# A change to a kernel

A Trainium2 kernel in raw Bass. Each change is traced through the code before it is run; then its result is given, and at the end why.

## The inputs

From the reference program:

~~~python
D_MODEL = 1024
BATCH = 1
SEQ = 512
DEPTH = 1
DEC_BATCH = 8
DEC_SEQ = 8
PAST_LEN = 2048
PAGE_SIZE = 128
SSM_WIDTH = D_MODEL // 2
SSM_GROUP = 16
SSM_GROUPS = SSM_WIDTH // SSM_GROUP
SSM_STATE = 64
DT_MIN = 0.001
DT_MAX = 0.1
SWA_HEADS = 8
SWA_KV_HEADS = 2
SWA_REP = SWA_HEADS // SWA_KV_HEADS
SWA_HEAD_DIM = 64
SWA_WIDTH = SWA_HEADS * SWA_HEAD_DIM
SWA_KV_WIDTH = SWA_KV_HEADS * SWA_HEAD_DIM
WINDOW = 128
REL_BUCKETS = 32
REL_MAX_DIST = 128
MEM_TOKENS = 256
MEM_HEADS = 4
MEM_HEAD_DIM = 128
MEM_WIDTH = MEM_HEADS * MEM_HEAD_DIM
N_BRANCHES = 3
IN_SPLITS = (SSM_WIDTH, SWA_WIDTH, SWA_KV_WIDTH, SWA_KV_WIDTH, MEM_WIDTH)
IN_COLS = sum(IN_SPLITS) + N_BRANCHES * D_MODEL
N_EXPERT_GROUPS = 4
EXPERTS_PER_GROUP = 8
N_EXPERTS = N_EXPERT_GROUPS * EXPERTS_PER_GROUP
TOP_K_IN_GROUP = 2
D_EXPERT = D_MODEL // 4
EPS = 1e-6
NEG_INF = -1e30
kernel_name = 'hybrid_s5_swa_sink_memx_hmoe_step'
~~~

The reference program's inputs, by name, type and shape:

~~~text
x_prompt: float32 [1, 512, 1024]
x_sample: float32 [8, 8, 1024]
cache_swa_k: float32 [1, 8, 128, 2, 64]
cache_swa_v: float32 [1, 8, 128, 2, 64]
state_ssm_re: float32 [1, 8, 32, 64]
state_ssm_im: float32 [1, 8, 32, 64]
cache_mem_k: float32 [1, 8, 256, 4, 128]
cache_mem_v: float32 [1, 8, 256, 4, 128]
mem_prompt: float32 [1, 256, 1024]
norm1_g: float32 [1, 1024]
w_in: float32 [1, 1024, 4864]
lam_re: float32 [1, 32, 64]
lam_im: float32 [1, 32, 64]
log_dt: float32 [1, 32]
bm_re: float32 [1, 32, 64, 16]
bm_im: float32 [1, 32, 64, 16]
cm_re: float32 [1, 32, 16, 64]
cm_im: float32 [1, 32, 16, 64]
d_skip: float32 [1, 512]
w_glu: float32 [1, 512, 512]
b_glu: float32 [1, 512]
sinks: float32 [1, 8]
rel_table: float32 [32, 8]
mem_norm_g: float32 [1, 1024]
w_mem_kv: float32 [1, 1024, 1024]
w_br_ssm: float32 [1, 512, 1024]
w_br_swa: float32 [1, 512, 1024]
w_br_mem: float32 [1, 512, 1024]
w_out: float32 [1, 1024, 1024]
norm2_g: float32 [1, 1024]
w_rg: float32 [1, 1024, 4]
b_rg: float32 [1, 4]
w_rexp: float32 [1, 1024, 32]
b_rexp: float32 [1, 32]
w_e_gate: float32 [1, 32, 1024, 256]
w_e_up: float32 [1, 32, 1024, 256]
w_e_down: float32 [1, 32, 256, 1024]
final_norm_g: float32 [1024]
~~~

## The kernel

This version passes the check below. Parts that the changes do not touch are left out, as marked.

~~~python
from contextlib import ExitStack
import concourse.bass as bass
from concourse import mybir
F32 = mybir.dt.float32
U32 = mybir.dt.uint32
I32 = mybir.dt.int32
ALU = mybir.AluOpType
ACT = mybir.ActivationFunctionType
AX = mybir.AxisListType.X
P = 128
D = 1024
KT = D // P
NP_, NB, NQ = 512, 8, 8
T = NP_ + NB * NQ
TT = 5
ROWS = [128, 128, 128, 128, 64]
TH = T // 2
G, CH, ST = 32, 16, 64
L = 8
NC = T // L
PC = NP_ // L
MEM, MH = 256, 4
MEM_SCALE = float(128) ** -0.5
SWA_SCALE = 0.125
NE, DE = 32, 256
PAIRS = 2 * T
RB = 64
OVER = 20
BLK = NE + OVER
NPAIR, NPAIR_ALL = NE // 2, BLK // 2
# ... lines 31 to 34 left out
EPS = 1e-6
# ... lines 36 to 40 left out
O_Z = 17408
O_O = 19712
O_H = O_Z
O_Q = 24320
# ... lines 45 to 48 left out
O_ID = 31360
O_ONE = 31488
O_SM = 31616
O_PW = 32640
O_A = 34368
# ... lines 54 to 60 left out
S_ST = 896
A_VT, A_Y, A_UC, A_TAIL = O_A, O_A + 4096, O_A + 8704, O_A + 12800
A_US = A_TAIL
A_KS = A_TAIL + 2560
A_S = A_TAIL
SLOTS = PC + NB + 1 + NB
# ... lines 67 to 76 stand in the diff
M_X2T = O_X + 2048
M_G2, M_GF, M_WR, M_BR = O_TH, O_TH + 1024, O_TH + 2048, O_TH + 2336
M_R = O_TH + 2372
M_XG, M_XGT = 22528, 24576
M_THE, M_HID, M_HT, M_YO = 26624, 27136, 27648, 28160
M_IDX = 30208
M_JUNK = O_PW
# ... lines 84 to 107 left out
R_NB, R_RA, R_OB, R_FL, R_OV = _take(96), _take(10), _take(10), _take(10), _take(10)
R_W0, R_W1, R_SS, R_EPS = _take(TT), _take(TT), _take(16), _take(1)
R_RH, R_EV, R_TB = _take(256), _take(128), _take(64)
R_BV, R_CNT = R_LG, R_TM
assert 10 * OVER <= 36 * TT + 8 * TT
assert _at[0] <= O_Z
def plan_jobs():
    jobs = ["ssq"] + [f"u{t}" for t in range(TT)] + [f"kv{t}" for t in range(TT)] + ["kT"]
# ... lines 116 to 119 left out
    jobs += [f"Z{i}" for i in range(4)] + ["ssqm"] + [f"mm{i}" for i in range(4)] + ["kmT"]
    jobs += [f"G{m}" for m in range(4)]
    n = len(UNITS)
    jobs += ["S0"]
# ... lines 124 to 129 stand in the diff
    for t in range(TT):
        jobs += [f"w0{t}"] + ([f"rk{t - 2}"] if t >= 2 else []) + [f"w1{t}"]
        jobs += ([f"x2T{t - 1}"] if t >= 1 else []) + ([f"tb{t - 2}"] if t >= 2 else [])
        jobs += [f"w2{t}"] + ([f"lg{t - 1}"] if t >= 1 else []) + [f"w3{t}"]
    jobs += [f"rk{TT - 2}", f"x2T{TT - 1}", f"tb{TT - 2}", f"lg{TT - 1}", f"rk{TT - 1}", f"tb{TT - 1}", "cnt"]
    return {j: i for i, j in enumerate(jobs)}
EARLY = 4
PIECES = [f"c{d}" for d in range(8)] + [f"g{j}{h}" for j in range(EARLY, EARLY + 3) for h in "ab"]
# ... lines 138 to 144 stand in the diff
def piece_block(piece):
# ... lines 146 to 153 stand in the diff
    u_d = nc.dram_tensor("u_rows", [T, 512], F32)
    k_d = nc.dram_tensor("k_pad", [G, CH, 240], F32)
    kvs_d = nc.dram_tensor("kv_sample", [64, 256], F32)
    x2_d = nc.dram_tensor("xn2_rows", [T, D], F32)
    y_d = nc.dram_tensor("expert_rows", [PAIRS, D], F32)
    def regions(name, dtype):
        tensors = []
        with ExitStack() as stack:
            for i, (start, end) in enumerate(REGIONS):
                tensors.append(stack.enter_context(nc.sbuf_tensor(f"{name}{i}", [P, end - start], dtype)))
        return tensors
    sb = regions("sb", F32)
    with ExitStack() as ctx:
        def sem(name):
            return ctx.enter_context(nc.semaphore(name))
        ps = [ctx.enter_context(nc.psum_tensor(f"ps{i}", [P, 1024], F32)) for i in range(4)]
        def view(tensors, off, dims, p0=0, pn=P):
# ... lines 171 to 175 left out
        def at(off, *dims, p0=0, pn=P):
            return view(sb, off, dims, p0, pn)
        def pat(i, off, *dims, p0=0, pn=P):
            return bass.AP(ps[i], p0 * 1024 + off, [[1024, pn]] + [[s, n] for s, n in dims])
        ident = at(O_ID, (1, 128))
        ps_ready = sem("ps_ready")
        ps_free = [sem(f"ps_free{i}") for i in range(4)]
        vec_step, act_step, pool_step = sem("vec_step"), sem("act_step"), sem("pool_step")
        w_ready = [sem(f"w_ready{i}") for i in range(RING)]
        w_used = sem("w_used")
        ld = {n: sem("ld_" + n) for n in ("small", "ssm", "xT0", "xT1", "const", "h0", "memT", "bias", "samp", "svn", "uc", "T",
                                          "x", "rows", "wr")}
        x_sq, ones_set, xn_ready = sem("x_sq"), sem("ones_set"), sem("xn_ready")
        u_sb, kv_sb, kT_sb, q_sb = sem("u_sb"), sem("kv_sb"), sem("kT_sb"), sem("q_sb")
        u_out, kvs_out, kz_out = sem("u_out"), sem("kvs_out"), sem("kz_out")
        exp_ssm, trig, ang_ready, par_ready = sem("exp_ssm"), sem("trig"), sem("ang_ready"), sem("par_ready")
        zero_set, y_built, vt_built = sem("zero_set"), sem("y_built"), sem("vt_built")
        ks_sb, vt_sb, ug_sb, b_sb = sem("ks_sb"), sem("vt_sb"), sem("ug_sb"), sem("b_sb")
        scan, scanned = sem("scan"), sem("scanned")
# ... lines 195 to 210 stand in the diff
        ew_ready = [sem(f"ew_ready{i}") for i in range(NSLOT)]
        ew_used = sem("ew_used")
        xg_ready = [sem(f"xg_ready{i}") for i in range(2)]
# ... lines 214 to 220 stand in the diff
            return J[job] % 4
        def filled(eng, job):
            eng.wait_ge(ps_ready, J[job] + 1)
        def free_count(job):
# ... lines 225 to 233 left out
        class Chain:
            def __init__(self, eng, step):
                self.eng, self.step, self.count, self.last = eng, step, {}, None
            def do(self, ins, to=None, value=None):
                to = self.step if to is None else to
                ins.then_inc(to, 1)
                self.count[id(to)] = self.count.get(id(to), 0) + 1
                self.last = (to, self.count[id(to)] if value is None else value)
            def free(self, ins, job):
                self.do(ins, ps_free[pair(job)], free_count(job))
            def settle(self):
                self.eng.wait_ge(*self.last)
        @block.sync
        def _(sp):
            sp.wait_ge(ld["xT1"], 16)
            for s in range(RING):
                sp.dma_start(at(O_W + s * WB, (1, WB)), wstream[s]).then_inc(w_ready[s], 16)
            with sp.Fori(1, NBLOCKS // RING) as r:
                for s in range(RING):
                    sp.wait_ge(w_used, r * RING + (s + 1 - RING))
                    sp.dma_start(at(O_W + s * WB, (1, WB)), wstream[r * RING + s]).then_inc(w_ready[s], 16)
            for b in range(NBLOCKS // RING * RING, NBLOCKS):
                sp.wait_ge(w_used, b + 1 - RING)
                sp.dma_start(at(O_W + (b % RING) * WB, (1, WB)), wstream[b]).then_inc(w_ready[b % RING], 16)
            def chunk(n, e):
                kind, i, h, x = CHUNKS[n]
                o = 4096 if kind == "d" else 2048 * h
                sp.dma_start(at(SLOTS_E[n % NSLOT], (1, 2048)), wexp[e, :, o:o + 2048]).then_inc(ew_ready[n % NSLOT], 16)
            filled(sp, f"O{len(UNITS) - 1}")
            sp.wait_ge(out_st, 16 * 7)
            sp.wait_ge(o_sb, len(UNITS))
            for n in range(9):
                chunk(n, 2 * CHUNKS[n][1] + CHUNKS[n][3])
            for n in range(9, 13):
                sp.wait_ge(w_used, NBLOCKS - 12 + n)
                chunk(n, 2 * CHUNKS[n][1] + CHUNKS[n][3])
            filled(sp, f"lg{TT - 1}")
            sp.wait_ge(x2_out[0], 48)
            sp.wait_ge(x2_out[1], 32)
            for n in range(13, N_MAIN):
                wait_pos(sp, ew_used, n + 1 - NSLOT)
                chunk(n, 2 * CHUNKS[n][1] + CHUNKS[n][3])
            with sp.If(overflow(sp) > 0):
                for n in range(N_MAIN, len(CHUNKS)):
                    j = 2 * (CHUNKS[n][1] - NPAIR) + CHUNKS[n][3]
# ... lines 279 to 284 stand in the diff
            def take(job):
                if J[job] >= 4:
                    pe.wait_ge(ps_free[pair(job)], J[job] // 4)
            def weights():
# ... lines 289 to 292 left out
            owed = []
            def signed(ins):
                if owed:
                    ins.then_inc(*owed.pop(0))
                return ins
            def mm(*a, **kw):
                return signed(nc.tensor.matmul(*a, **kw))
            def turn_tile(*a):
                return signed(nc.tensor.transpose(*a))
# ... lines 302 to 398 left out
            for i in range(4):
                take(f"Y{i}")
                for n in range(8):
                    g = 8 * i + n
                    dst = pat(pair(f"Y{i}"), n * 128, (1, 128), pn=NC)
# ... lines 404 to 426 left out
            for i in range(4):
# ... lines 428 to 431 left out
                last.then_inc(ps_ready, 1)
# ... lines 433 to 439 left out
            last.then_inc(ps_ready, 1)
            pe.wait_ge(z_sb, 4)
            w = weights()
            for m in range(4):
                columns(f"G{m}", w + m * 128, 512, O_Z, 4).then_inc(ps_ready, 1)
            owed.append((w_used, 1))
            def scores(n):
# ... lines 447 to 449 left out
                if kind == "w":
                    k0, kn = (a - 1, 256) if a else (0, 128)
                    for m in range(4):
                        last = mm(pat(p, m * 256, (1, kn)), at(O_Q + m * T + a * 128, (1, 128), p0=64 * b, pn=64),
                                  at(O_KT + k0 * 128, (1, kn), p0=64 * b, pn=64), start=True, stop=True)
                elif kind == "m":
                    for h in range(MH):
                        last = mm(pat(p, h * 256, (1, MEM)), at(O_QM + h * T + a * 128, (1, 128)),
# ... lines 458 to 485 stand in the diff
                take(f"T{n}")
                p = pair(f"T{n}")
                sc = A_SC + (n % 2) * 1024
                if kind in "wm":
# ... lines 490 to 501 left out
                last.then_inc(ps_ready, 1)
            def outputs(n):
# ... lines 504 to 507 left out
                pt = A_PT + (n % 2) * 1024
# ... lines 509 to 514 left out
                elif kind == "m":
                    for h in range(MH):
                        for kb in range(2):
                            last = mm(pat(p, h * 128, (1, 128)), at(A_MKV + kb * 1024 + 512 + h * 128, (1, 128)),
                                      at(pt + kb * 512 + h * 128, (1, 128)), start=(kb == 0), stop=(kb == 1))
                elif kind == "ws":
# ... lines 521 to 546 stand in the diff
            pe.wait_ge(kmT_sb, 1)
            pe.wait_ge(mkv_sb, 4)
            n_units = len(UNITS)
            held, pieces_left = {}, list(PIECES)
            def piece(name):
# ... lines 552 to 555 left out
                if kind == "g":
                    half = "ab".index(name[-1])
                    take(name)
                    for kt in range(KT):
                        last = mm(pat(pair(name), 0, (1, TH)), at(w + (n % 2) * 128 + kt * 256, (1, 128)),
                                  at(O_X + kt * T + half * TH, (1, TH)), start=(kt == 0), stop=(kt == KT - 1))
                else:
                    src = {"c": O_Z, "p": O_O + n // 8 * 2304}[kind]
# ... lines 564 to 570 stand in the diff
                last.then_inc(ps_ready, 1)
                pieces_left.pop(0)
                done = 0
# ... lines 574 to 580 left out
            scores(0)
            for n in range(n_units + 1):
                if n + 1 < n_units:
# ... lines 584 to 589 stand in the diff
                    turn(n)
            for q in pieces_at(n_units + 1):
                piece(q)
            pe.wait_ge(gate_used, 16)
            def turn_norm(t):
# ... lines 595 to 600 left out
                last.then_inc(ps_ready, 1)
            def logits(t):
# ... lines 603 to 608 left out
                last.then_inc(ps_ready, 1)
            def ranks(t):
# ... lines 611 to 613 left out
                dst = pat(pair(f"rk{t}"), 0, (1, 32), pn=R)
# ... lines 615 to 728 left out
        def _(act):
            c = Chain(act, act_step)
            fn = nc.scalar.activation
# ... lines 732 to 745 left out
            def root(ap):
                roots[0] += 1
                act.wait_ge(ms_ready, roots[0])
                fn(ap, ap, ACT.Sqrt).then_inc(root_ready, 1)
            root(at(O_RS, (1, T)))
            def copy_out(job, dst, src, to, **kw):
                filled(act, job)
                c.free(fn(dst, src, ACT.Copy, **kw), job)
                act.wait_ge(*c.last)
                act.sem_inc(to, 1)
# ... lines 756 to 779 left out
            def early_gate(j):
                job = f"g{j}"
                filled(act, job)
                c.free(fn(at(O_UG + j * T, (TH, 2), (1, TH)), pat(pair(job), 0, (512, 2), (1, TH)), ACT.Tanh, scale=0.5), job)
            for i in range(4):
# ... lines 785 to 787 left out
                fn(at(A_GL + (i % 2) * 1024, (1, 1024), pn=NC), at(A_GL + (i % 2) * 1024, (1, 1024), pn=NC), ACT.Tanh,
                   scale=0.7978845608028654).then_inc(gelu_th, 1)
# ... lines 790 to 792 left out
            act.sem_inc(gate_sb, EARLY)
            for i in range(4):
# ... lines 795 to 803 left out
                act.sem_inc(z_sb, 1)
            act.wait_ge(ld["memT"], 16)
            fn(at(A_MV, (1, KT * MEM)), at(A_MK, (1, KT * MEM)), ACT.Square).then_inc(memsq, 1)
# ... lines 807 to 811 left out
            for m in range(4):
                filled(act, f"G{m}")
                c.free(fn(at(A_THG + m * T, (TH, 2), (1, TH)), pat(pair(f"G{m}"), 0, (512, 2), (1, TH)), ACT.Tanh, scale=0.5,
                          bias=at(O_SM + S_BG + m, (1, 1))), f"G{m}")
# ... lines 816 to 822 stand in the diff
                sc = A_SC + (n % 2) * 1024
                if n >= 2:
                    filled(act, f"T{n - 2}")
                if kind in ("w", "ws"):
                    keys = 136 if kind == "ws" else (256 if a else 128)
                    for m in range(4):
                        fn(at(sc + m * 256, (1, keys)), at(sc + m * 256, (1, keys)), ACT.Exp,
                           bias=at(stat(n, 1) + m, (1, 1)), accum_out=at(stat(n, 3) + m, (1, 1)))
                    fn(at(stat(n, 4), (1, 4)), at(stat(n, 2), (1, 4)), ACT.Exp).then_inc(exp_ready, 1)
                else:
                    for m in range(4 if kind == "m" else 1):
                        ins = fn(at(sc + m * 256, (1, 256)), pat(pair(f"S{n}"), m * 256, (1, 256)), ACT.Exp, scale=MEM_SCALE,
                                 bias=at(stat(n, 1) + m, (1, 1)), accum_out=at(stat(n, 3) + m, (1, 1)))
# ... lines 836 to 838 left out
            def turned(n):
# ... lines 840 to 843 left out
                p, pt = pair(f"T{n}"), A_PT + (n % 2) * 1024
# ... lines 845 to 852 left out
                act.sem_inc(pt_ready, 1)
            def output(n):
                kind, a, b = UNITS[n]
                filled(act, f"O{n}")
                p = pair(f"O{n}")
                if kind == "w":
# ... lines 859 to 875 stand in the diff
                if j >= EARLY + 3:
                    act.wait_ge(gate_used, j - 2)
                c.free(fn(at(gate_slot(j) + half * TH, (1, TH)), pat(pair(name), 0, (1, TH)), ACT.Tanh, scale=0.5), name)
                if half:
                    act.wait_ge(*c.last)
                    act.sem_inc(gate_sb, 1)
            n_units = len(UNITS)
            exponentials(0)
# ... lines 884 to 890 stand in the diff
                        gate_half(q)
                if n < n_units:
                    turned(n)
# ... lines 894 to 900 left out
            for t in range(TT):
# ... lines 902 to 905 left out
                ss = at(R_SS + t, (1, 1), pn=R)
                fn(at(M_JUNK, (1, D), pn=R), at(O_H + t * D, (1, D), pn=R), ACT.Square, accum_out=ss).then_inc(ss2, 1)
                act.wait_ge(ss2, t + 1)
                fn(ss, ss, ACT.Sqrt, scale=1.0 / D, bias=at(R_EPS, (1, 1), pn=R)).then_inc(rt_ready, 1)
            copy_x2T(TT - 1)
            act.wait_ge(gate_d, 1)
            fn(at(R_GE, (1, 20)), at(R_GE, (1, 20)), ACT.Exp).then_inc(gate_e, 1)
            fn(at(R_ED, (1, 5)), at(R_ED, (1, 5)), ACT.Exp).then_inc(gate_e, 1)
            def rows_turned(i):
                act.wait_ge(xt_ps, i + 1)
                wait_pos(act, gu_ps, i - 1)
                fn(at(M_XGT + (i % 2) * 1024, (1, 1024)), pat(0, 0, (1, 1024)), ACT.Copy).then_inc(xT_sb, 1)
            def hidden_turned(i):
                act.wait_ge(hT_ps, i + 1)
                wait_pos(act, y_ps, i - 1)
                fn(at(M_HT + (i % 2) * 256, (1, 256)), pat(2, 0, (1, 256)), ACT.Copy).then_inc(hT_sb, 1)
# ... lines 922 to 932 left out
                    if i < i1 - 1:
                        rows_turned(i + 1)
                hidden_turned(i1 - 1)
# ... lines 936 to 953 stand in the diff
            v = nc.vector
            def sm(k, n=32, p0=0, pn=P):
                return at(O_SM + S_T + 32 * k, (1, n), p0=p0, pn=pn)
            def op(ins, settle=True):
                c.do(ins)
                if settle:
                    c.settle()
            roots = [0]
            def inverse(ap):
                c.settle()
                dve.sem_inc(ms_ready, 1)
                roots[0] += 1
                dve.wait_ge(root_ready, roots[0])
                op(v.reciprocal(ap, ap))
            v.memset(at(O_ONE, (1, 128)), 1.0).then_inc(ones_set, 1)
            v.memset(at(A_ZERO, (1, 112)), 0.0).then_inc(zero_set, 1)
            dve.wait_ge(ld["small"], 16)
# ... lines 971 to 986 left out
            for kt in range(KT):
                ins = v.scalar_tensor_tensor(at(O_X + kt * T, (1, T)), at(O_X + kt * T, (1, T)),
# ... lines 989 to 1047 left out
            for hf in range(2):
                dims = ((144, 16), (CH, 9), (1, CH))
                g0 = 16 * hf
                dst = at(A_Y + g0 * 144, *dims)
# ... lines 1052 to 1055 left out
                ins = v.tensor_tensor(at(A_Y + g0 * 144, (1, 2304)), at(A_Y + g0 * 144, (1, 2304)), at(tmp, (1, 2304)), ALU.add)
# ... lines 1057 to 1061 left out
            for hf in range(2):
# ... lines 1063 to 1068 left out
                ins = v.tensor_tensor(at(O_O + g0 * 128, (1, 2048)), at(O_O + g0 * 128, (1, 2048)), at(tmp, (1, 2048)), ALU.add)
# ... lines 1070 to 1122 left out
            CS = SLOTS * G
            def advance(src, dst, k):
# ... lines 1125 to 1130 left out
                for comp, term in ((0, 3), (1, 2)):
                    part = at(A_S + comp * CS + dst, (1, G))
# ... lines 1133 to 1138 left out
            for n in range(NB):
                src, dst = (64 + n) * G, (73 + n) * G
# ... lines 1141 to 1147 left out
            dve.sem_inc(scanned, 1)
# ... lines 1149 to 1168 left out
            for kt in range(KT):
                ins = v.scalar_tensor_tensor(at(A_MK + kt * MEM, (1, MEM)), at(A_MK + kt * MEM, (1, MEM)),
                                             at(O_SM + S_GM + kt, (1, 1)), at(O_RS, (1, MEM)), ALU.mult, ALU.mult)
                c.do(ins, memn if kt == KT - 1 else None)
            dve.wait_ge(thg_sb, 1)
            ins = v.scalar_tensor_tensor(at(O_Z, (1, 4 * T)), at(A_THG, (1, 4 * T)), 1.0, at(O_Z, (1, 4 * T)), ALU.add, ALU.mult)
# ... lines 1175 to 1181 stand in the diff
                if n >= 2:
                    filled(dve, f"T{n - 2}")
                p, sc = pair(f"S{n}"), A_SC + (n % 2) * 1024
                if kind in ("w", "ws"):
                    if kind == "w":
                        keys, k0 = (256, 0) if a else (128, 128)
# ... lines 1188 to 1190 left out
                        if n == 0:
                            dve.wait_ge(ld["bias"], 16)
                        c.free(v.scalar_tensor_tensor(sc_v, ps_v, SWA_SCALE, bias_v, ALU.mult, ALU.add), f"S{n}")
                    else:
                        keys = 136
                        sc_v = at(sc, (256, 4), (1, keys))
                        sink = at(O_SM + S_SS, (1, 2), (0, 2))
                        for kv in range(2):
                            ins = v.scalar_tensor_tensor(at(sc + kv * 512, (256, 2), (1, keys)),
# ... lines 1200 to 1210 left out
                else:
                    m = 4 if kind == "m" else 1
                    op(v.tensor_reduce(stat(n, 0, m), pat(p, 0, (256, m), (1, 256)), AX, ALU.max))
                    c.do(v.tensor_scalar(stat(n, 1, m), stat(n, 0, m), -MEM_SCALE, None, ALU.mult), stat_ready)
            def divide(n):
                kind, a, b = UNITS[n]
                if kind in ("w", "ws"):
                    dve.wait_ge(exp_ready, n + 1)
                else:
                    dve.wait_ge(ps_free[pair(f"S{n}")], free_count(f"S{n}"))
# ... lines 1221 to 1244 stand in the diff
                d = n % 8
                m0 = at(O_TH + d * T, (1, T))
                gate = O_TH + d * T if kind == "c" else gate_slot(n)
                if kind == "p":
# ... lines 1249 to 1257 left out
            n_units = len(UNITS)
            maxima(0)
            for n in range(n_units + 2):
                if n + 1 < n_units:
# ... lines 1262 to 1275 stand in the diff
            c.settle()
            dve.wait_ge(ld["x"], 16 * TT)
            dve.wait_ge(ld["rows"], 32)
            op(v.memset(at(R_LG, (1, 36 * TT)), 0.0), False)
            op(v.memset(at(R_GP, (1, 8 * TT)), -3.0e38), False)
            c.do(v.memset(at(R_EPS, (1, 1)), EPS), eps_set)
            dve.wait_ge(ld["wr"], 16)
            n5 = TT
            def add_h(b, t):
                R, job = ROWS[t], f"w{b}{t}"
# ... lines 1286 to 1289 left out
                dve.sem_inc(h_ready, 1)
            def norm(t):
                R = ROWS[t]
                ss = at(R_SS + t, (1, 1), pn=R)
# ... lines 1294 to 1300 left out
            def choose(t):
# ... lines 1302 to 1329 left out
                if t:
                    ins = v.tensor_tensor(mc, at(R_MC + 32 * (t - 1), (1, 32)), at(R_M + 32 * t, (1, 32)), ALU.add)
# ... lines 1332 to 1343 left out
            def add_table(t):
                filled(dve, f"tb{t}")
                tb, part = at(R_TB, (1, NPAIR)), pat(pair(f"tb{t}"), 0, (1, NPAIR))
# ... lines 1347 to 1378 left out
            cnt, nb, inc, ovo = R_CNT, R_NB, R_NB + 32, R_NB + 64
# ... lines 1380 to 1441 left out
            def combine(t):
                R = ROWS[t]
                h = at(O_H + t * D, (1, D), pn=R)
                dve.wait_ge(y_ld[t], 32)
                op(v.scalar_tensor_tensor(h, at(A_WG + t * 2048, (1, D), pn=R), at(R_W0 + t, (1, 1), pn=R), h, ALU.mult, ALU.add))
                c.do(v.scalar_tensor_tensor(h, at(A_WG + t * 2048 + D, (1, D), pn=R), at(R_W1 + t, (1, 1), pn=R), h,
                                            ALU.mult, ALU.add), y_sum)
            def finish(t):
# ... lines 1450 to 1458 stand in the diff
                if t + 1 < TT:
                    combine(t + 1)
                finish(t)
        @block.gpsimd
        def _(pool):
            stores = [0]
            def store(dst, src):
                pool.dma_start(dst, src).then_inc(out_st, 16)
                stores[0] += 1
# ... lines 1468 to 1475 left out
            pool.dma_start(at(A_UC, (1, 4096), pn=NC), u_d[:, :].rearrange("(c j) f -> c (j f)", j=L)).then_inc(ld["uc"], 16)
# ... lines 1477 to 1484 left out
            pool.dma_start(at(A_S + 64 * G, (SLOTS * G, 2), (1, NB * G)), h0).then_inc(ld["h0"], 16)
            filled(pool, "B3")
            for s in range(L):
                pool.dma_start(at(A_VT, (128, G), (1, 128), p0=CH * s, pn=CH),
                               k_d[:, :, 112 - CH * s:240 - CH * s].rearrange("g h c -> h g c")).then_inc(ld["T"], 16)
            store(out_kvp, at(O_KV + 3 * 256, (1, 256)))
            pool.wait_ge(scanned, 1)
            store(out_ssm, at(A_S + 72 * G, (1, 9 * G)))
            filled(pool, "Y3")
# ... lines 1494 to 1500 stand in the diff
            filled(pool, "Z3")
            pool.dma_start(at(A_BI, (1, 2048)), bias).then_inc(ld["bias"], 16)
            pool.dma_start(at(A_SV, (1, 1024)), sv).then_inc(ld["svn"], 16)
            pool.wait_ge(ld["svn"], 16)
            pool.dma_start(at(A_SVN, (128, NB), (1, 128), pn=NQ),
                           kvs_d[:, 128:256].rearrange("(b q) f -> q b f", q=NQ)).then_inc(svn_ready, 16)
            store(out_sk[:, 0:120, :], cache_k[:, 8:128, :])
            store(out_sv[:, 0:120, :], cache_v[:, 8:128, :])
            store(out_sk[:, 120:128, :], kvs_d[:, 0:128].rearrange("(b q) f -> b q f", q=NQ))
# ... lines 1510 to 1530 stand in the diff
                pool.dma_start(at(O_H + t * D, (1, D), pn=R), x[t * 128:t * 128 + R, :]).then_inc(ld["x"], 16)
            pool.wait_ge(gate_used, 16)
            pool.dma_start(at(M_G2, (1, 2048)), bass.AP(rows.tensor, rows.offset, [[0, P], [1, 2048]])).then_inc(ld["rows"], 16)
            pool.dma_start(at(M_WR, (1, 324)), wr).then_inc(ld["wr"], 16)
            pool.dma_start(at(R_TRI, (1, N_CONST - 128)), const[:, 128:N_CONST]).then_inc(ld["rows"], 16)
            for t in range(TT):
# ... lines 1537 to 1541 left out
                pool.dma_start(x2_d[t * 128:t * 128 + R, :], at(M_X2 + (t % 2) * 1024, (1, D), pn=R)).then_inc(x2_out[t % 2], 16)
# ... lines 1543 to 1552 left out
            def scatter(i):
                pool.wait_ge(y_copied, i + 1)
                pool.indirect_dma_start(
                    out=y_d[:, :], out_offset=bass.IndirectOffsetOnAxis(at(M_IDX + i, (1, 1)).bitcast(U32), 0),
                    in_=at(M_YO + (i % 2) * 1024, (1, D)), in_offset=None,
                    bounds_check=PAIRS - 1, oob_is_err=False).then_inc(y_sent[i % 2], 16)
            def pairs(i0, i1):
# ... lines 1560 to 1566 left out
                scatter(i1 - 1)
                for s in range(2):
                    pool.wait_ge(y_sent[s], 16 * (i1 // 2))
            pairs(0, NPAIR)
# ... lines 1571 to 1585 stand in the diff
    return w.reshape(-1, P, w.shape[1]).transpose(1, 0, 2).reshape(P, -1)
def kernel(**inputs):
    import numpy as np
    import concourse.bacc as bacc
# ... lines 1590 to 1592 left out
    cat, tile = np.concatenate, np.tile
# ... lines 1594 to 1611 left out
    at = np.cumsum([0, 512, 512, 256, 512])
# ... lines 1613 to 1626 left out
    for kind, i in BRANCH_BLOCKS:
# ... lines 1628 to 1637 left out
    table = cat([a["rel_table"], np.full((1, 8), -1e30, f32)])
    def biases(rows, keys):
        dist = rows[:, None] + P - keys[None, :]
# ... lines 1641 to 1647 stand in the diff
    mkT = a["cache_mem_k"][0].transpose(0, 3, 2, 1).reshape(NB, P, -1)
    mv = a["cache_mem_v"][0].reshape(NB, 2, P, 512).transpose(0, 2, 1, 3).reshape(NB, P, -1)
    pid = 1 + cat([k * T + t * 128 + ar(P)[:, None] for k in range(2) for t in range(TT)], axis=1)
# ... lines 1651 to 1654 left out
    ins = dict(small=small, ssm=ssm, h0=h0, xT=xT, x=x, memT=memT, wstream=wstream, wexp=wexp, bias=bias, sbias=sbias,
               skT=skT, sv=sv, mkT=mkT, mv=mv, cache_k=ck, cache_v=cv, const=const.astype(f32), rows=rows, wr=wr)
# ... lines 1657 to 1675 left out
~~~

## The check

Each version is built for the chip and then run in the instruction-level simulator with its race detector on. The run must end, and the outputs must be finite and agree with the reference within bounds. A version can fail by a data race, a semaphore race, a deadlock, NaN or inf, wrong values, a read of memory that it has not written, or a refusal by the build. The simulator fills memory that was never written with NaN and refuses most reads of bytes that still belong to an earlier tile.

## Change 1, to the kernel above

~~~diff
--- before.py
+++ after.py
@@ -67,10 +67,10 @@
 A_ZERO = A_TAIL + 5184
 A_UP = A_TAIL
 A_MK, A_MV = O_A, O_A + 2048
-A_MKV, A_KMT, A_SB, A_SKT = O_A + 4096, O_A + 6144, O_A + 7168, O_A + 7440
-A_SC, A_PT, A_BI, A_SV, A_SVN, A_QZ = O_A + 8528, O_A + 10576, O_A + 12624, O_A + 14672, O_A + 15696, O_A + 16720
+A_MKV, A_KMT, A_SB, A_SKT = O_A + 4096, O_A + 6144, O_A + 7168, O_A + 7444
+A_SC, A_PT, A_BI, A_SV, A_SVN = O_A + 8532, O_A + 10580, O_A + 12628, O_A + 14676, O_A + 15700
+A_QZ, A_QS, A_SEL = O_A + 16724, O_A + 17748, O_A + 18004
 A_THG = O_A + 8704
-O_QZS = A_QZ
 O_QM = O_O + 2304
 A_WG = O_A
 M_X2 = O_X
@@ -124,6 +124,7 @@
     for i in range(n + 1):
         jobs += [f"S{i + 1}"] if i + 1 < n else []
         jobs += [f"O{i - 1}"] if i >= 1 else []
+        jobs += [f"R{i - 2}"] if i >= 2 and UNITS[i - 2][0] in ("ws", "ms") else []
         jobs += pieces_at(i)
         jobs += [f"T{i}"] if i < n else []
     jobs += pieces_at(n + 1)
@@ -138,7 +139,7 @@
 PIECES += [f"p{j}" for j in range(EARLY)]
 for _j in range(EARLY, 16):
     PIECES += [f"p{_j}"] + ([f"g{_j + 3}a", f"g{_j + 3}b"] if _j + 3 < 16 else [])
-FILL = [2, 2, 1, 1, 1, 1, 2, 1, 1, 2, 2, 2, 2, 2, 2, 0]
+FILL = [1, 1, 1, 1, 1, 1, 1, 1, 1, 1, 2, 2, 4, 4, 4, 4]
 def pieces_at(step):
     first = sum(FILL[:step])
     return PIECES[first:first + FILL[step]] if step < len(FILL) else PIECES[first:]
@@ -146,8 +147,10 @@
     kind, n = piece[0], int(piece[1:].rstrip("ab"))
     return kind, n // (2 if kind == "g" else 4)
 BRANCH_BLOCKS = list(dict.fromkeys(piece_block(q) for q in PIECES))
-UNITS = [("w", qt, kv) for qt in range(4) for kv in range(2)]
-UNITS += [("ws", 0, 0)] + [("m", qt, 0) for qt in range(4)] + [("ms", 0, 0), ("ms", 1, 0)]
+UNITS = [("w", qt, kv) for qt in range(2) for kv in range(2)] + [("ms", 0, 0)]
+UNITS += [("w", qt, kv) for qt in range(2, 4) for kv in range(2)] + [("ws", 0, 0), ("ms", 1, 0)]
+UNITS += [("m", qt, 0) for qt in range(4)]
+SAMPLE = [n for n, unit in enumerate(UNITS) if unit[0] in ("ws", "ms")]
 J = plan_jobs()
 def build(nc, small, ssm, h0, xT, x, memT, wstream, wexp, bias, sbias, skT, sv, mkT, mv, cache_k, cache_v,
           const, rows, wr, out_y, out_kvp, out_mem, out_sk, out_sv, out_ssm):
@@ -195,16 +198,16 @@
         yc_sb, gelu_in, gelu_th, zc_ready, z_sb = sem("yc_sb"), sem("gelu_in"), sem("gelu_th"), sem("zc_ready"), sem("z_sb")
         qm_sb, memn, memsq, mkv_sb, kmT_sb, thg_sb, zz_ready = (sem(n) for n in (
             "qm_sb", "memn", "memsq", "mkv_sb", "kmT_sb", "thg_sb", "zz_ready"))
-        qz_ready, qzs_ready = sem("qz_ready"), sem("qzs_ready")
+        qz_ready, sel_ready = sem("qz_ready"), sem("sel_ready")
         stat_ready, exp_ready, p_ready, pt_ready, o_sb = (sem(n) for n in (
             "stat_ready", "exp_ready", "p_ready", "pt_ready", "o_sb"))
-        ldmk, ldmv = [sem("ldmk0"), sem("ldmk1")], [sem("ldmv0"), sem("ldmv1")]
+        ld_kv = [sem(f"ld_kv{i}") for i in range(4)]
         gate_sb, gate_used, h_ready = sem("gate_sb"), sem("gate_used"), sem("h_ready")
         ss2, rt_ready, x2_ready, x2T_sb, gate_d, gate_e, m_onehot, oh_ready, idx_ready = (
             sem(n) for n in ("ss2", "rt_ready", "x2_ready", "x2T_sb", "gate_d", "gate_e", "m_onehot", "oh_ready", "idx_ready"))
         oh2_ready, tb2_ps, eps_set, over_step = sem("oh2_ready"), sem("tb2_ps"), sem("eps_set"), sem("over_step")
         xg_clear = sem("xg_clear")
-        mk_used, mv_used, t_ready, svn_ready, up_sb, ms_ready, root_ready = sem("mk_used"), sem("mv_used"), sem("t_ready"), sem("svn_ready"), sem("up_sb"), sem("ms_ready"), sem("root_ready")
+        t_ready, svn_ready, up_sb, ms_ready, root_ready = sem("t_ready"), sem("svn_ready"), sem("up_sb"), sem("ms_ready"), sem("root_ready")
         k_out = [sem(f"k_out{i}") for i in range(4)]
         x2_out = [sem(f"x2_out{i}") for i in range(2)]
         y_ld = [sem(f"y_ld{i}") for i in range(TT)]
@@ -214,7 +217,7 @@
         y_sent = [sem(f"y_sent{i}") for i in range(2)]
         xt_ps, xT_sb, gu_ps, th_ready, hid_ready, hT_ps, hT_sb, y_ps, y_copied = (
             sem(n) for n in ("xt_ps", "xT_sb", "gu_ps", "th_ready", "hid_ready", "hT_ps", "hT_sb", "y_ps", "y_copied"))
-        ssf, y_sum, y_done = sem("ssf"), sem("y_sum"), sem("y_done")
+        ssf, rootf, y_sum, y_done, y_st = (sem(n) for n in ("ssf", "rootf", "y_sum", "y_done", "y_st"))
         out_st = sem("out_st")
         block = ctx.enter_context(nc.Block())
         def pair(job):
@@ -279,6 +282,20 @@
                     e = sp.value_load(at(M_IDX + 256 + j, (1, 1), pn=1).bitcast(I32), min_val=0, max_val=NE - 1)
                     sp.wait_ge(ew_used, n + 1 - NSLOT)
                     chunk(n, e)
+                for s in range(2):
+                    sp.wait_ge(y_sent[s], 16 * (NPAIR_ALL // 2))
+            for s in range(2):
+                sp.wait_ge(y_sent[s], 16 * (NPAIR // 2))
+            for t in range(TT):
+                R = ROWS[t]
+                for k in range(2):
+                    sp.dma_start(at(A_WG + t * 2048 + k * D, (1, D), pn=R),
+                                 y_d[k * T + t * 128:k * T + t * 128 + R, :]).then_inc(y_ld[t], 16)
+            for t in range(TT):
+                R = ROWS[t]
+                sp.wait_ge(y_done, t + 1)
+                sp.dma_start(out_y[t * 128:t * 128 + R, :], at(O_H + t * D, (1, D), pn=R)).then_inc(y_st, 16)
+            sp.wait_ge(y_st, 16 * TT)
         @block.tensor
         def _(pe):
             blocks_taken = [0]
@@ -458,28 +475,21 @@
                                   at(A_KMT + h * MEM, (1, MEM)), start=True, stop=True)
                 elif kind == "ws":
                     pe.wait_ge(ld["samp"], 48)
-                    pe.wait_ge(qzs_ready, 1)
-                    for kv in range(2):
-                        for hf in range(2):
-                            for b4 in range(4):
-                                last = mm(pat(p, (kv * 2 + hf) * 256, (1, 136)),
-                                          at(O_QZS + hf * 512 + b4 * 128, (1, 128), p0=64 * kv, pn=64),
-                                          at(A_SKT + (4 * hf + b4) * 136, (1, 136), p0=64 * kv, pn=64),
-                                          start=(b4 == 0), stop=(b4 == 3))
+                    pe.wait_ge(qz_ready, 2)
+                    for bb in range(NB):
+                        for kv in range(2):
+                            last = mm(pat(p, kv * 512 + bb // 4 * 256, (1, 136), p0=32 * (bb % 4), pn=32),
+                                      at(A_QS + bb * 32, (1, 32), p0=64 * kv, pn=64),
+                                      at(A_SKT + bb * 136, (1, 136), p0=64 * kv, pn=64), start=True, stop=True)
                 else:
-                    pe.wait_ge(qz_ready, a + 1)
+                    pe.wait_ge(qz_ready, 2)
                     for b4 in range(4):
-                        bb = 4 * a + b4
-                        pe.wait_ge(ldmk[bb % 2], 16 * (bb // 2 + 1))
-                        for h in range(MH):
-                            last = mm(pat(p, 0, (1, MEM)), at(A_QZ + (b4 * 4 + h) * 128, (1, 128)),
-                                      at(A_MK + (bb % 2) * 1024 + h * MEM, (1, MEM)),
-                                      start=(b4 == 0 and h == 0), stop=(b4 == 3 and h == 3))
-                        if b4 < 3:
-                            last.then_inc(mk_used, 1)
+                        pe.wait_ge(ld_kv[b4], 16 * (2 * a + 1))
+                    for h in range(MH):
+                        for b4 in range(4):
+                            last = mm(pat(p, 0, (1, MEM), p0=32 * b4, pn=32), at(A_QZ + (4 * a + b4) * 128 + h * 32, (1, 32)),
+                                      at(A_MK + b4 * 1024 + h * MEM, (1, MEM)), start=(h == 0), stop=(h == MH - 1))
                 last.then_inc(ps_ready, 1)
-                if kind == "ms":
-                    owed.append((mk_used, 1))
             def turn(n):
                 kind, a, b = UNITS[n]
                 pe.wait_ge(p_ready, n + 1)
@@ -521,26 +531,30 @@
                     pe.wait_ge(ld["svn"], 16)
                     pe.wait_ge(svn_ready, 16)
                     for kv in range(2):
-                        for bb in range(NB):
-                            dst = pat(p, kv * 256 + bb * 32, (1, 32), pn=64)
-                            col = (kv * 2 + bb // 4) * 128 + (bb % 4) * 32
-                            mm(dst, at(A_SV + bb * 128 + kv * 64, (1, 64)), at(pt + col, (1, 32)), start=True, stop=False)
-                            last = mm(dst, at(A_SVN + bb * 128 + kv * 64, (1, 64), pn=8),
-                                      at(pt + 512 + col, (1, 32), pn=8), start=False, stop=True)
+                        for hf in range(2):
+                            for b4 in range(4):
+                                bb, row = 4 * hf + b4, (kv * 2 + hf) * 128 + b4 * 32
+                                dst = pat(p, hf * 128 + kv * 64, (1, 64), p0=32 * b4, pn=32)
+                                mm(dst, at(pt + row, (1, 32)), at(A_SV + bb * 128 + kv * 64, (1, 64)), start=True, stop=False)
+                            for b4 in range(4):
+                                bb, row = 4 * hf + b4, (kv * 2 + hf) * 128 + b4 * 32
+                                dst = pat(p, hf * 128 + kv * 64, (1, 64), p0=32 * b4, pn=32)
+                                last = mm(dst, at(pt + 512 + row, (1, 32), pn=8),
+                                          at(A_SVN + bb * 128 + kv * 64, (1, 64), pn=8), start=False, stop=True)
                 else:
                     for b4 in range(4):
-                        bb = 4 * a + b4
-                        pe.wait_ge(ldmv[bb % 2], 16 * (bb // 2 + 1))
-                        for h in range(MH):
-                            for kb in range(2):
-                                last = mm(pat(p, (b4 * 4 + h) * 8, (1, 8)),
-                                          at(A_MV + (bb % 2) * 1024 + kb * 512 + h * 128, (1, 128)),
-                                          at(pt + kb * 128 + (b4 * 4 + h) * 8, (1, 8)), start=(kb == 0), stop=(kb == 1))
-                        if b4 < 3:
-                            last.then_inc(mv_used, 1)
+                        pe.wait_ge(ld_kv[b4], 16 * (2 * a + 2))
+                    for kb in range(2):
+                        for b4 in range(4):
+                            last = mm(pat(p, 0, (1, 512), p0=32 * b4, pn=32), at(pt + kb * 128 + b4 * 32, (1, 32)),
+                                      at(A_MK + b4 * 1024 + kb * 512, (1, 512)), start=(kb == 0), stop=(kb == 1))
                 last.then_inc(ps_ready, 1)
-                if kind == "ms":
-                    owed.append((mv_used, 1))
+            def rotate(n):
+                pe.wait_ge(sel_ready, SAMPLE.index(n) + 1)
+                take(f"R{n}")
+                for k in range(2 if UNITS[n][0] == "ws" else 1):
+                    last = turn_tile(pat(pair(f"R{n}"), k * 128, (1, 128)), at(A_SEL + k * 128, (1, 128)), ident)
+                last.then_inc(ps_ready, 1)
             pe.wait_ge(kT_sb, 1)
             pe.wait_ge(q_sb, 4)
             pe.wait_ge(qm_sb, 4)
@@ -564,7 +578,7 @@
                     if name == "c0":
                         pe.wait_ge(zz_ready, 1)
                     if name == "p0":
-                        pe.wait_ge(o_sb, 9)
+                        pe.wait_ge(o_sb, 10)
                     if name == "p8":
                         pe.wait_ge(o_sb, n_units)
                     last = columns(name, w + (n % 4) * 512, 128, src, 4)
@@ -584,6 +598,8 @@
                     scores(n + 1)
                 if n >= 1:
                     outputs(n - 1)
+                if n - 2 in SAMPLE:
+                    rotate(n - 2)
                 for q in pieces_at(n):
                     piece(q)
                 if n < n_units:
@@ -816,7 +832,7 @@
             act.wait_ge(*c.last)
             act.sem_inc(thg_sb, 1)
             def stat(n, k):
-                return O_SM + S_ST + (n % 2) * 24 + 4 * k
+                return O_SM + S_ST + (n % 2) * 28 + 4 * k
             def exponentials(n):
                 kind, a, b = UNITS[n]
                 act.wait_ge(stat_ready, n + 1)
@@ -859,17 +875,13 @@
                     ins = fn(at(O_O + a * 128, (T, 4), (1, 128), p0=64 * b, pn=64), pat(p, 0, (128, 4), (1, 128), pn=64), ACT.Copy)
                 elif kind == "m":
                     ins = fn(at(O_O + 2304 + a * 128, (T, 4), (1, 128)), pat(p, 0, (128, 4), (1, 128)), ACT.Copy)
-                elif kind == "ws":
-                    for kv in range(2):
-                        ins = fn(at(O_O + 512, (NQ, NB), (T, 4), (1, NQ), p0=64 * kv, pn=64),
-                                 pat(p, kv * 256, (32, NB), (8, 4), (1, NQ), pn=64), ACT.Copy)
-                        if kv == 0:
-                            c.do(ins)
-                else:
-                    ins = fn(at(O_O + 2304 + 512 + a * 32, (NQ, 4), (T, 4), (1, NQ)), pat(p, 0, (32, 4), (8, 4), (1, NQ)), ACT.Copy)
                 c.free(ins, f"O{n}")
                 act.wait_ge(*c.last)
                 act.sem_inc(o_sb, 1)
+            def rotated(n):
+                kind, a, b = UNITS[n]
+                dst, nb = (O_O + 512, NB) if kind == "ws" else (O_O + 2304 + 512 + a * 32, 4)
+                copy_out(f"R{n}", at(dst, (NQ, nb), (T, 4), (1, NQ)), pat(pair(f"R{n}"), 0, (32, nb), (8, 4), (1, NQ)), o_sb)
             def gate_half(name):
                 j, half = int(name[1:-1]), "ab".index(name[-1])
                 filled(act, name)
@@ -884,7 +896,9 @@
             for n in range(n_units + 2):
                 if n + 1 < n_units:
                     exponentials(n + 1)
-                if 1 <= n <= n_units:
+                if n - 2 in SAMPLE:
+                    rotated(n - 2)
+                if 1 <= n <= n_units and n - 1 not in SAMPLE:
                     output(n - 1)
                 for q in pieces_at(n):
                     if q[0] == "g":
@@ -936,18 +950,14 @@
             pairs(0, NPAIR)
             with act.If(overflow(act) > 0):
                 pairs(NPAIR, NPAIR_ALL)
-            def square(t):
-                R = ROWS[t]
+            fn(at(R_SS + 15, (1, 1)), at(R_EPS, (1, 1)), ACT.Sqrt)
+            for t in range(TT):
+                R = ROWS[t]
+                ss = at(R_SS + 8 + t, (1, 1), pn=R)
                 act.wait_ge(y_sum, t + 1)
-                if t:
-                    act.wait_ge(ssf, t)
-                fn(at(M_JUNK, (1, D), pn=R), at(O_H + t * D, (1, D), pn=R), ACT.Square,
-                   accum_out=at(R_SS + 8 + t, (1, 1), pn=R)).then_inc(ssf, 1)
-            square(0)
-            for t in range(TT):
-                if t + 1 < TT:
-                    square(t + 1)
-                root(at(R_SS + 8 + t, (1, 1), pn=ROWS[t]))
+                fn(at(M_JUNK, (1, D), pn=R), at(O_H + t * D, (1, D), pn=R), ACT.Square, accum_out=ss).then_inc(ssf, 1)
+                act.wait_ge(ssf, t + 1)
+                fn(ss, ss, ACT.Sqrt, scale=1.0 / D, bias=at(R_EPS, (1, 1), pn=R)).then_inc(rootf, 1)
         @block.vector
         def _(dve):
             c = Chain(dve, vec_step)
@@ -1175,7 +1185,7 @@
             c.do(ins, zz_ready)
             c.settle()
             def stat(n, k, m=4):
-                return at(O_SM + S_ST + (n % 2) * 24 + 4 * k, (1, m))
+                return at(O_SM + S_ST + (n % 2) * 28 + 4 * k, (1, m))
             def maxima(n):
                 kind, a, b = UNITS[n]
                 filled(dve, f"S{n}")
@@ -1221,24 +1231,40 @@
                 sc = A_SC + (n % 2) * 1024
                 m = 1 if kind == "ms" else 4
                 if kind in ("w", "ws"):
-                    keys = 136 if kind == "ws" else (256 if a else 128)
                     op(v.tensor_tensor(stat(n, 3), stat(n, 3), stat(n, 4), ALU.add))
+                if kind == "ws":
+                    c.do(v.reciprocal(stat(n, 5), stat(n, 3)), p_ready)
+                elif kind == "ms":
+                    op(v.reciprocal(stat(n, 5, 1), stat(n, 3, 1)))
+                    c.do(v.tensor_scalar(stat(n, 6), at(A_SB + 272, (1, 4)), stat(n, 5, 1), None, ALU.mult), p_ready)
+                else:
+                    keys = 256 if kind == "m" or a else 128
                     op(v.reciprocal(stat(n, 5), stat(n, 3)))
+                    c.do(v.tensor_tensor(at(sc, (256, 4), (1, keys)), at(sc, (256, 4), (1, keys)),
+                                         at(O_SM + S_ST + (n % 2) * 28 + 20, (1, 4), (0, keys)), ALU.mult), p_ready)
+            def select(n):
+                k, job, base = SAMPLE.index(n), f"O{n}", O_SM + S_ST + (n % 2) * 28
+                if k:
+                    filled(dve, f"R{SAMPLE[k - 1]}")
+                filled(dve, job)
+                if UNITS[n][0] == "ws":
+                    out = (128, 2), (64, 2), (1, 64)
+                    c.free(v.tensor_tensor(at(A_SEL, *out), pat(pair(job), 0, *out), at(base + 20, (1, 2), (2, 2), (0, 64)),
+                                           ALU.mult), job)
+                    c.settle()
+                    dve.sem_inc(sel_ready, 1)
                 else:
-                    keys = 256
-                    op(v.reciprocal(stat(n, 5, m), stat(n, 3, m)))
-                c.do(v.tensor_tensor(at(sc, (256, m), (1, keys)), at(sc, (256, m), (1, keys)),
-                                     at(O_SM + S_ST + (n % 2) * 24 + 20, (1, m), (0, keys)), ALU.mult), p_ready)
+                    c.free(v.tensor_tensor(at(A_SEL + 128, (128, 4), (1, 128)), pat(pair(job), 0, (128, 4), (1, 128)),
+                                           at(base + 24, (1, 4), (0, 128)), ALU.mult), job)
+                    c.settle()
+                    c.do(v.tensor_reduce(at(A_SEL, (1, 128)), at(A_SEL + 128, (1, 128), (128, 4)), AX, ALU.add), sel_ready)
             dve.wait_ge(z_sb, 4)
-            op(v.memset(at(O_QZS, (1, 1024)), 0.0), False)
+            op(v.memset(at(A_QZ, (1, 1024)), 0.0), False)
             dve.wait_ge(q_sb, 4)
+            dve.wait_ge(qm_sb, 4)
             c.settle()
-            for hf in range(2):
-                c.do(v.tensor_copy(at(O_QZS + hf * 512, (128 + 32, 4), (8, 4), (1, NQ)),
-                                   at(O_Q + 512 + hf * 32, (NQ, 4), (T, 4), (1, NQ))), qzs_ready if hf else None)
-            def place(half):
-                c.do(v.tensor_copy(at(A_QZ, (4 * 136, 4), (136, 4), (1, NQ)), at(O_QM + 512 + half * 32, (NQ, 4), (T, 4), (1, NQ))),
-                     qz_ready)
+            c.do(v.tensor_copy(at(A_QS, (32, NB), (8, 4), (1, NQ)), at(O_Q + 512, (NQ, NB), (T, 4), (1, NQ))), qz_ready)
+            c.do(v.tensor_copy(at(A_QZ, (128, NB), (40, 4), (1, NQ)), at(O_QM + 512, (NQ, NB), (T, 4), (1, NQ))), qz_ready)
             def piece(name):
                 kind, n = name[0], int(name[1:])
                 filled(dve, name)
@@ -1262,14 +1288,8 @@
                     maxima(n + 1)
                 if n < n_units:
                     divide(n)
-                if n < n_units and UNITS[n][0] == "ws":
-                    op(v.memset(at(A_QZ, (1, 2048)), 0.0), False)
-                    dve.wait_ge(qm_sb, 4)
-                    c.settle()
-                    place(0)
-                if n + 1 < n_units and UNITS[n + 1] == ("ms", 0, 0):
-                    filled(dve, f"S{n + 1}")
-                    place(1)
+                if n - 1 in SAMPLE:
+                    select(n - 1)
                 for q in pieces_at(n):
                     if q[0] != "g":
                         piece(q)
@@ -1450,9 +1470,8 @@
                 R = ROWS[t]
                 h = at(O_H + t * D, (1, D), pn=R)
                 ss = at(R_SS + 8 + t, (1, 1), pn=R)
-                dve.wait_ge(ssf, t + 1)
-                op(v.tensor_scalar(ss, ss, 1.0 / D, EPS, ALU.mult, ALU.add))
-                inverse(ss)
+                dve.wait_ge(rootf, t + 1)
+                op(v.reciprocal(ss, ss))
                 c.do(v.scalar_tensor_tensor(h, h, ss, at(M_GF, (1, D), pn=R), ALU.mult, ALU.mult), y_done)
             combine(0)
             for t in range(TT):
@@ -1494,7 +1513,7 @@
             pool.dma_start(at(A_MK, (1, KT * MEM)), memT).then_inc(ld["memT"], 16)
             pool.wait_ge(kvs_out, 16)
             pool.dma_start(at(A_SKT, (136, NB), (1, 128)), skT[:, :, :]).then_inc(ld["samp"], 16)
-            pool.dma_start(at(A_SB, (1, 272)), sbias).then_inc(ld["samp"], 16)
+            pool.dma_start(at(A_SB, (1, 276)), sbias).then_inc(ld["samp"], 16)
             pool.wait_ge(kT_sb, 1)
             pool.dma_start(at(A_SKT + 128, (136, NB), (1, NQ)), at(O_KT + 512, (NQ, NB), (1, NQ))).then_inc(ld["samp"], 16)
             pool.wait_ge(zc_ready, 4)
@@ -1510,21 +1529,12 @@
             store(out_sv[:, 120:128, :], kvs_d[:, 128:256].rearrange("(b q) f -> b q f", q=NQ))
             pool.wait_ge(mkv_sb, 4)
             store(out_mem.rearrange("(t p) f -> p t f", p=128), at(A_MKV, (1024, 2), (1, 1024)))
-            def load_k(b):
-                if b >= 2:
-                    pool.wait_ge(mk_used, b - 1)
-                pool.dma_start(at(A_MK + (b % 2) * 1024, (1, 1024)), mkT[b]).then_inc(ldmk[b % 2], 16)
-            def load_v(b):
-                if b >= 2:
-                    pool.wait_ge(mv_used, b - 1)
-                pool.dma_start(at(A_MV + (b % 2) * 1024, (1, 1024)), mv[b]).then_inc(ldmv[b % 2], 16)
-            for b in range(2):
-                load_k(b)
-                load_v(b)
-            for b in range(2, NB):
-                load_k(b)
-            for b in range(2, NB):
-                load_v(b)
+            for a in range(2):
+                for part, src in enumerate((mkT, mv)):
+                    if part or a:
+                        filled(pool, f"{'S' if part else 'O'}{UNITS.index(('ms', a if part else a - 1, 0))}")
+                    for b4 in range(4):
+                        pool.dma_start(at(A_MK + b4 * 1024, (1, 1024)), src[4 * a + b4]).then_inc(ld_kv[b4], 16)
             for t in range(TT):
                 R = ROWS[t]
                 filled(pool, ("c7", "c7", "p7", "p7", "p15")[t])
@@ -1571,15 +1581,6 @@
             with pool.If(overflow(pool) > 0):
                 pool.wait_ge(idx_ready, 3)
                 pairs(NPAIR, NPAIR_ALL)
-            for t in range(TT):
-                R = ROWS[t]
-                for k in range(2):
-                    pool.dma_start(at(A_WG + t * 2048 + k * D, (1, D), pn=R),
-                                   y_d[k * T + t * 128:k * T + t * 128 + R, :]).then_inc(y_ld[t], 16)
-            for t in range(TT):
-                R = ROWS[t]
-                pool.wait_ge(y_done, t + 1)
-                store(out_y[t * 128:t * 128 + R, :], at(O_H + t * D, (1, D), pn=R))
             pool.wait_ge(out_st, 16 * stores[0])
 def columns_block(w, cols):
     w = w[:, cols]
@@ -1641,7 +1642,8 @@
         return table[np.where((dist >= 0) & (dist < P), bucket[np.clip(dist, 0, P - 1)], 32)]
     bias = biases(ar(P), ar(256)).transpose(0, 2, 1).reshape(P, -1)
     sb_ = biases(ar(NQ), ar(136)).transpose(0, 2, 1).reshape(NQ, 2, 4, 136)
-    sbias = tile(sb_.transpose(2, 0, 1, 3).reshape(32, -1), (4, 1))
+    own_head = np.repeat(np.eye(4, dtype=f32), NQ, axis=0)
+    sbias = tile(cat([sb_.transpose(2, 0, 1, 3).reshape(32, -1), own_head], axis=1), (4, 1))
     ck, cv = (a[m][0].reshape(NB, P, P) for m in ("cache_swa_k", "cache_swa_v"))
     skT = ck.transpose(2, 0, 1)
     sv = cv.transpose(1, 0, 2).reshape(P, -1)
~~~

### Trace

**Step 1. Hunks in order.**
- Constants: A_SB grows to 276 columns, buffers behind it move by 4, A_QS and A_SEL appear, O_QZS goes.
- plan_jobs: jobs R{n}. FILL and UNITS reordered, SAMPLE added.
- Semaphores: sel_ready, ld_kv[4], rootf, y_st in; qzs_ready, ldmk, ldmv, mk_used, mv_used out.
- sync: takes over the y_d loads and out_y stores.
- tensor: sample scores and outputs per 32-partition quadrant, rotate(n); p0 waits o_sb 10.
- scalar: stat stride 28, rotated(n), new tail with fused sqrt.
- vector: divide, select, A_QS/A_QZ placement, finish.
- gpsimd: A_SB load of 276, ld_kv loads.
- host: own_head appended to sbias.

**Step 2. Layout.** From O_A: A_SB 7168+276=7444, A_SKT +1088=8532, A_SC +2048=10580, A_PT 12628, A_BI 14676, A_SV 15700, A_SVN 16724, A_QZ 17748, A_QS 18004, A_SEL +640=18644. The old end was 16720+2048=18768, so the new end is lower. A_QS crosses the last words of A_S (ends 17984) and A_ZERO (17984 to 18096). Its write follows `dve.wait_ge(z_sb, 4)`, which follows the Y and Z jobs. The lines draining A_ZERO are left out. No fault shows.

**Step 3. Unit order.** Units 0-3 are w, 4 is ms(0), 5-8 w, 9 ws, 10 ms(1), 11-14 m. SAMPLE=[4,9,10], n_units=15. R4, R9, R10 are planned at i=6, 11, 12, after O{i-1}, matching `if n - 2 in SAMPLE: rotate(n - 2)`.

**Step 4. Pieces and o_sb.** FILL sums to 30. Steps 0-11 take 14 pieces, c0..c7 and g4a..g6b; step 12 takes p0..p3. o_sb reaches 4 after unit 3, 5 with rotated(4), 9 with output(8), 10 with rotated(9). Thus `pe.wait_ge(o_sb, 10)` covers every SWA unit. At PE step 12 it needs R9 from step 11, so it can be met. p8 waits for 15, reached by output(14).

**Step 5. Can the four PSUM pairs lock?** At step 12 the jobs are S13, O11, R10, p0, p1, p2, p3, T12. p1 needs S13 freed by exponentials(13), the first act of ACT's step 12. p2 needs O11, which ACT frees after rotated(10). p3 needs R10. T12 needs p0, freed on Vector after divide(12) and before the next step. At step 5, O4 is freed by select(4), after divide(5), which T5 needs. O5 needs O4 free, and select(4) waits only for O4 and earlier work. No cycle appears. g10 waits gate_used 8 and p7 precedes it in step 15, so that chain closes too.

**Step 6. Quadrant matmuls.** ws scores place kv at column `kv * 512`, so row tiles 0-63 and 64-127 use different banks, as the Trainium skill's PSUM page asks of row tiles. ms scores open four groups in one bank, each in its own quadrant `p0=32 * b4`; has_written clearing is per bank and quadrant, so h=0 of b4=1 leaves b4=0 alone. ws outputs finish hf=0 before hf=1 starts in the same quadrant.

**Step 7. Values.** A_QZ column is 128b+40h+q = 128b+32h+(8h+q); block h feeds rows 32·b4+8h+q. The ms output holds 4×128 columns; own_head times the reciprocal keeps the right head and the reduce sums them. The ws scale index steps 1 for hf and 2 for kv, matching m=kv*2+hf. Rotation restores dims to partitions, and the copies use (32, nb), (8, 4), (1, 8). The values agree.

**Step 8. Statistics slots.** select(n-1) runs after maxima(n+1), which shares its parity slot. maxima and the exponentials touch k=0..4; select reads k=5 or 6, rewritten only by divide(n+1). The stride 28 keeps these apart.

**Step 9. A_SEL and sel_ready.** select(9) waits R4, select(10) waits R9. sel_ready rises to 1, 2, 3, in order, from Vector alone. After select(10), Chain records (sel_ready, 2) although the value is 3; a settle straight after it would be weak. The printed steps show no Vector reader of A_SEL behind a settle on sel_ready, and PE waits for 3.

**Step 10. Sample cache loads.** K for a=0 goes into A_MK..A_MK+4096 after mkv_sb 4; V follows `filled S4`; K for a=1 follows O4; V follows S10. PE waits 16, 32, 48, 64 on each ld_kv. Each buffer has its own semaphore and one transfer in flight. This closes.

**Step 11. Who orders A_SB + 272?** divide(4) executes
`c.do(v.tensor_scalar(stat(n, 6), at(A_SB + 272, (1, 4)), stat(n, 5, 1), None, ALU.mult), p_ready)`.
The bytes come from `pool.dma_start(at(A_SB, (1, 276)), sbias).then_inc(ld["samp"], 16)`. The only printed wait on that semaphore is `pe.wait_ge(ld["samp"], 48)` in scores of kind ws, which is unit 9. The ms branch waits qz_ready and ld_kv. divide(4) runs at Vector step 4, having done maxima(5) of a w unit: its waits include bias, S and T jobs, and ps_free of S4. None of them names samp. Before the change nothing in an ms unit read A_SB, and ws came first.

**Step 12. Could something else order it?** ld_kv transfers are issued later on the same gpsimd queue, and PE waits for them before S4. But issue order is not completion order: the Trainium skill's DMA page tells an author to rely on the transfer's own completion semaphore and not on a shared queue. Its account of strongly ordered increments makes actual staleness unlikely, since both transfers span 128 partitions; that is not a wait on samp. Pool waits kT_sb, zc_ready, Z3, svn and mkv_sb after issuing A_SB, never samp. Vector lines 1149 to 1168 are left out and nothing printed shows a samp wait there. No printed wait on samp stands between the DMA write and the read.

**Step 13. Tail.** sync waits y_sent 128, or 208 inside the overflow branch, before y_d is read and A_WG overwritten. ssf, rootf, y_done, y_st form a clean chain. R_SS+15 lies in its 16 columns. out_st ends at seven stores, matching `16 * 7`.

**Step 14. Weighing.** One likely fault stands out: moving ms(0) ahead of ws leaves Vector reading the head mask with no printed wait on samp. In time the data would probably be there, so values and NaN are less likely; a race detector should report the pair. The remaining chance of passing rests on a detector that treats one queue's transfers as completing in order, or on an unseen wait. The forecast is a data race at A_SB in divide(4).

Verdict before the run: it fails with a data race (chance of passing: 27 in 100).

### Result

The version deadlocked.

~~~text
DeadlockException: Deadlock detected!
simulate(): machine quiescent with 7 timeline(s) still parked — deadlock:
  The program has branches, so an instruction said to be still to come may never run.
  Core 0: DVE is stuck at I-6162 (TensorTensor, kernel.py:1234): exp_ready (Sem166) is 9 and must be >= 10. Everything found on this core that adds to it has run; ACT I-5060 (Activation, kernel.py:847) is the last in program order.
  Core 0: PL is stuck at I-7042 (DMACopy, kernel.py:1541): ps_ready (Sem100) is 110 and must be >= 146. PE I-2566 (Matmult, kernel.py:318) would add 1, but comes 8 instructions after I-2558, where PE is stuck; 96 more instructions would add to it.
  Core 0: SP is stuck at I-7311 (FusedRegOps, just before kernel.py:257): w_used (Sem112) is 20 and must be >= 21. PE I-2628 (Matmult, kernel.py:318) would add 1, but comes 64 instructions after I-2558, where PE is stuck; 10 more instructions would add to it.
  Core 0: PE is stuck at I-2558 (EventSemaphore, just before kernel.py:318): p_ready (Sem167) is 9 and must be >= 10. DVE I-6164 (Reciprocal, kernel.py:1236) would add 1, but comes 1 instruction after I-6162, where DVE is stuck; 5 more instructions would add to it.
  Core 0: ACT is stuck at I-5084 (EventSemaphore, just before kernel.py:862): ps_ready (Sem100) is 110 and must be >= 111. PE I-2566 (Matmult, kernel.py:318) would add 1, but comes 8 instructions after I-2558, where PE is stuck; 96 more instructions would add to it.
~~~

## Trying a fix

The message leaves Vector at the `tensor_tensor` of `divide`, with `exp_ready` at 9 against 10 and nothing left to raise it. Only the w and ws branch of `exponentials` carries `.then_inc(exp_ready, 1)`: eight w units and one ws make 9. `divide` waits `n + 1`, which held while those units came first. The new UNITS puts ms(0) at index 4. From unit 5 the wait asks one too many; units 5 to 8 get it from the following unit's exponentials, but behind ws, unit 9, stands an ms, which adds none. So `p_ready` stays at 9, PE stops, and ACT, PL and SP wait on its `ps_ready` and `w_used`. The wait must count only w and ws units up to n; that keeps the new order. The same reordering left the read of `A_SB + 272`, found in step 11, without a wait on `samp`, so it gets one.

~~~diff
--- before.py
+++ after.py
@@ -1226,5 +1226,5 @@
                 kind, a, b = UNITS[n]
                 if kind in ("w", "ws"):
-                    dve.wait_ge(exp_ready, n + 1)
+                    dve.wait_ge(exp_ready, sum(unit[0] in ("w", "ws") for unit in UNITS[:n + 1]))
                 else:
                     dve.wait_ge(ps_free[pair(f"S{n}")], free_count(f"S{n}"))
@@ -1236,4 +1236,5 @@
                     c.do(v.reciprocal(stat(n, 5), stat(n, 3)), p_ready)
                 elif kind == "ms":
+                    dve.wait_ge(ld["samp"], 48)
                     op(v.reciprocal(stat(n, 5, 1), stat(n, 3, 1)))
                     c.do(v.tensor_scalar(stat(n, 6), at(A_SB + 272, (1, 4)), stat(n, 5, 1), None, ALU.mult), p_ready)
~~~

Unit 5 now waits for 5 and unit 9 for 9, each raised by its own exponentials. The three `samp` loads stand before the `bias` load that unit 0 already needs, so the added wait closes no cycle. Jobs from R9 onward, the p pieces and the new tail have not run yet and may hide another fault, as may reused words such as `A_SEL` or the widened statistics slots. The recounted chains agree, so a pass is likelier than not. Chance of passing: 77 in 100.

The patched version passed the check.

The run confirms the count for `exp_ready`: every job now ends and the outputs agree. It was not run on a chip. Counting only w and ws units cures the fault and gives up nothing of the new order. The added wait on `samp` was not tested alone: the failing run had passed `divide(4)` without reporting a race, so its need is not proven. The low count that step 9 found in `select` is left as it was: `dve.sem_inc(sel_ready, 1)` bypasses Chain, but no printed Vector line reads `A_SEL` behind a settle on it.

## Why change 1 failed

A wait for position plus one is the right count only while this unit and every earlier one raise the semaphore. Before the change the window units filled positions 0-8, so the position plus one equalled the count, and the "m" and "ms" units behind them were ordered through `ps_free`.

The rule comes from the code and the message. A chip would hang too: the Trainium skill, "Debugging Trainium Hangs", lists unsatisfiable semaphore waits as a cause (not run).

The trace in hindsight. Step 5 went wrong. It searched the PSUM pairs for a lock and relied on "after divide(12)" and "after divide(5)" without counting what `divide` waits for. Step 11 listed the waits of `divide(4)` and never looked at the window branch. No step tallied `exp_ready`, although step 3 had written out the new order. Step 4's "so it can be met" was false for the same reason: PE stops before the `turn` of unit 9, in its step 9, and never reaches R9 or p0.

Steps 11, 12 and 14 forecast a race on `A_SB + 272`. The failing run got past `divide(4)` and ended in the deadlock, with no race reported. The patched version adds a wait there, so its pass does not show whether one was needed. Step 12 rightly keeps issue order apart from completion order.

The totals in steps 4 and 13 recount correctly.

To carry over. When a change reorders a list of mixed units, recount every wait written as position plus one against the increments of only those kinds that raise that semaphore, up to the last such unit.
